# A change to a kernel

A Trainium2 kernel in Tile. Each change is traced through the code before it is run; then its result is given, and at the end why.

## The inputs

From the reference program:

~~~python
D_MODEL = 1024
BATCH = 1
SEQ = 1024
DEPTH = 2
DEC_BATCH = 8
DEC_SEQ = 8
PAST_LEN = 1024
PAGE_SIZE = 128
N_MIXERS = 2
N_NSA_LAYERS = (DEPTH + 1) // 2
N_DIFF_LAYERS = DEPTH // 2
NSA_HEADS = 16
NSA_KV_HEADS = 2
NSA_HEAD_DIM = D_MODEL // NSA_HEADS
NSA_GROUP = NSA_HEADS // NSA_KV_HEADS
CMP_BLOCK = 32
CMP_STRIDE = 16
CMP_HIDDEN = 4 * NSA_HEAD_DIM
SEL_BLOCK = 64
SEL_TOPK = 16
WINDOW = 512
NSA_IN = NSA_HEADS * NSA_HEAD_DIM + 6 * NSA_KV_HEADS * NSA_HEAD_DIM + 3 * NSA_HEADS
DIFF_HEADS = 8
DIFF_DIM = D_MODEL // (2 * DIFF_HEADS)
DIFF_IN = 3 * D_MODEL
D_FF = 4 * D_MODEL
Q_BLOCK = 128
ROPE_THETA = 10000.0
EPS = 1e-6
NEG = -1e30
FORCE = 1e6
kernel_name = "nsa_diffattn_hybrid_step"
_drawn_inputs = setup_inputs
def setup_inputs(seed: int = 0) -> dict:
    key = jax.random.key(seed)
    ks = jax.random.split(key, 24)
    nrm = jax.random.normal
    f32 = jnp.float32
    n_pages = PAST_LEN // PAGE_SIZE
    n_used = DEC_BATCH * n_pages
    n_pool = n_used + n_used // 4
    perm = jax.random.permutation(ks[0], n_pool)
    page_table = perm[:n_used].reshape(DEC_BATCH, n_pages).astype(jnp.int32)
    Hk, dh = NSA_KV_HEADS, NSA_HEAD_DIM
    return {
        "x_prompt": nrm(ks[1], (BATCH, SEQ, D_MODEL), f32),
        "x_sample": nrm(ks[2], (DEC_BATCH, DEC_SEQ, D_MODEL), f32),
        "cache_nsa_cmp": nrm(ks[3], (N_NSA_LAYERS, n_pool, PAGE_SIZE, 2, Hk, dh), f32),
        "cache_nsa_sel": nrm(ks[4], (N_NSA_LAYERS, n_pool, PAGE_SIZE, 2, Hk, dh), f32),
        "state_nsa_win": nrm(ks[5], (N_NSA_LAYERS, DEC_BATCH, min(WINDOW, PAST_LEN), 2, Hk, dh), f32),
        "cache_diff_kv": nrm(ks[6], (N_DIFF_LAYERS, n_pool, PAGE_SIZE, 2, DIFF_HEADS, 2 * DIFF_DIM), f32),
        "page_table": page_table,
        "norm_mix": 1.0 + 0.02 * nrm(ks[7], (DEPTH, D_MODEL), f32),
        "norm_mlp": 1.0 + 0.02 * nrm(ks[8], (DEPTH, D_MODEL), f32),
        "norm_final": 1.0 + 0.02 * nrm(ks[9], (D_MODEL,), f32),
        "nsa_w_in": nrm(ks[10], (N_NSA_LAYERS, D_MODEL, NSA_IN), f32) * D_MODEL ** -0.5,
        "nsa_cmp_pe": 0.1 * nrm(ks[11], (N_NSA_LAYERS, 2, CMP_BLOCK, dh), f32),
        "nsa_cmp_w1": nrm(ks[12], (N_NSA_LAYERS, 2, CMP_BLOCK * dh, CMP_HIDDEN), f32) * (CMP_BLOCK * dh) ** -0.5,
        "nsa_cmp_w2": nrm(ks[13], (N_NSA_LAYERS, 2, CMP_HIDDEN, dh), f32) * CMP_HIDDEN ** -0.5,
        "nsa_w_out": nrm(ks[14], (N_NSA_LAYERS, NSA_HEADS * dh, D_MODEL), f32) * (NSA_HEADS * dh) ** -0.5,
        "diff_w_in": nrm(ks[15], (N_DIFF_LAYERS, D_MODEL, DIFF_IN), f32) * D_MODEL ** -0.5,
        "diff_lambda": 0.1 * nrm(ks[16], (N_DIFF_LAYERS, 4, DIFF_DIM), f32),
        "diff_subnorm": 1.0 + 0.02 * nrm(ks[17], (N_DIFF_LAYERS, 2 * DIFF_DIM), f32),
        "diff_w_out": nrm(ks[18], (N_DIFF_LAYERS, D_MODEL, D_MODEL), f32) * D_MODEL ** -0.5,
        "mlp_w_up": nrm(ks[19], (DEPTH, D_MODEL, D_FF), f32) * D_MODEL ** -0.5,
        "mlp_w_down": nrm(ks[20], (DEPTH, D_FF, D_MODEL), f32) * D_FF ** -0.5,
    }
def setup_inputs(seed=0):
    import zlib
    import numpy as np
    out = dict(_drawn_inputs(seed))
    spreads = {}
    factors = {'norm_mix': 2.776, 'norm_final': 2.848, 'diff_subnorm': 7.243}
    for name, (base, spread) in spreads.items():
        noise = np.random.default_rng([zlib.crc32(name.encode()), seed]).standard_normal(out[name].shape)
        drawn = base * np.exp(spread * noise) if base else spread * noise
        out[name] = __import__('jax').numpy.asarray(drawn.astype(out[name].dtype))
    for name, factor in factors.items():
        out[name] = (out[name] * factor).astype(out[name].dtype)
    return out
~~~

## The kernel

This version passes the check below. Parts that the changes do not touch are left out, as marked.

~~~python
import math
from contextlib import ExitStack
import numpy as np
import concourse.bass as bass
import concourse.tile as tile
from concourse import mybir
F32 = mybir.dt.float32
F32R = mybir.dt.float32r
BF = mybir.dt.bfloat16
I32 = mybir.dt.int32
AF = mybir.ActivationFunctionType
OP = mybir.AluOpType
# ... lines 13 to 15 left out
T = 1088
NP = 1024
# ... lines 18 to 21 left out
TRB, SB, AVB, KTB, KTT, VTB, VLAG, WTB, PLAG, PB, SEND = 3, 3, 2, 6, 4, 4, 5, 4, 6, 4, 0.92
# ... lines 23 to 27 left out
class Pool:
    def __init__(self, pool):
        self.pool = pool
    def __call__(self, name, shape, dt=F32, bufs=None):
        if bufs is None:
# ... lines 33 to 42 left out
def run(gen):
    for _ in gen:
        pass
def stagger(gens):
    order = [(t + (i + 0.5) * d / n, k) for k, (t, d, n, _) in enumerate(gens) for i in range(n)]
    for _, k in sorted(order):
        next(gens[k][3], None)
    for g in gens:
        run(g[3])
class Step:
# ... lines 53 to 62 left out
    def pool(self, ctx, bufs=1, space=None, side=None):
        self.n_pool += 1
        kw = {"reuse_waits": "tile"} if space is None else {"space": space, "reuse_waits": "tile"}
        if side is not None:
            kw["side"] = side
        return Pool(ctx.enter_context(self.tc.tile_pool(name=f"p{self.n_pool}", bufs=bufs, **kw)))
# ... lines 69 to 81 left out
    def tr(self, out, x, n):
        return self.nc.tensor.transpose(out, x, self.ident[:n, :n])
    def rsqrt(self, pool, y, m):
# ... lines 85 to 88 left out
        for _ in range(3):
# ... lines 90 to 92 left out
    def pages(self, b):
# ... lines 94 to 97 left out
        if len(self.page_dmas) >= 12:
            with self.tc.issue_after(self.page_dmas[-12].ins):
# ... lines 100 to 107 left out
    def setup(self, ctx):
# ... lines 109 to 112 left out
        self.zq = self.dram("zq", [T, 1024])
        self.zkv = self.dram("zkv", [T, 768])
        self.zg = self.dram("zg", [64, 48])
        self.zq2 = [self.dram(f"zq2{i}", [T, 512]) for i in range(2)]
# ... lines 117 to 129 left out
        self.x_saved = self.dram("x_saved", [128, 8, T])
    def new_x(self, ctx):
        self.xT = self.pool(ctx, side="right")("xT", [128, 8, T])
    def new_w(self, ctx):
        self.wp = self.pool(ctx, bufs=2, side="right")
# ... lines 135 to 137 left out
    def new_h(self, ctx):
        hp = self.pool(ctx, side="right")
        self.hh = hp("hh", [128, 8, T], F32R)
        self.hl = hp("hl", [128, 8, T], F32R)
        self.acc = hp("acc", [128, T])
# ... lines 143 to 145 left out
    def new_o(self, ctx):
        self.op = self.pool(ctx, bufs=9)
        return [self.op("oT", [128, T]) for _ in range(8)]
# ... lines 149 to 162 left out
        ps = pp("tr", [128, 4, 128])[:, 0, 0:32]
        self.tr(ps, rows, 32)
        nc.vector.tensor_copy(self.gam.rearrange("p (l i) k -> p i l k", i=2), ps.rearrange("p (i l k) -> p i l k", i=2, l=2))
    def load_x(self, sp, pp, t, ssq):
# ... lines 167 to 175 left out
        for half in range(2):
            ks = slice(half * 4, half * 4 + 4)
            ps = pp("tr", [128, 4, 128])[:, :, :n]
            for i in range(4):
                kt = 4 * half + i
                self.tr(ps[:, i, :], xt[:n, kt * 128:(kt + 1) * 128], n)
# ... lines 182 to 193 left out
        nc.vector.tensor_reduce(ssq[:n, t:t + 1], part[:n], AX.X, OP.add)
    def feed(self, sq, gi, kt, c0, c1):
        nc = self.nc
        x = self.xT[:, kt, c0:c1]
        if gi is not None:
            g = self.gam[:, gi, kt:kt + 1]
            h = self.hh[:, kt, c0:c1]
            nc.scalar.activation(h, x, AF.Copy, scale=g)
            nc.vector.scalar_tensor_tensor(self.hl[:, kt, c0:c1], x, g, h.bitcast(F32), op0=OP.mult, op1=OP.subtract)
        a = self.acc[:, c0:c1]
        if kt == 0:
# ... lines 205 to 209 left out
        eng = nc.vector if kt == 7 else eng
# ... lines 211 to 225 left out
        ps = self.pp(tag, [128, 512], bufs=4)
# ... lines 227 to 243 left out
    def in_proj(self, w, chunks, evac, load=False):
        nc = self.nc
        with ExitStack() as ctx:
            lp, fp, sp, wp = (self.pool(ctx) for _ in range(4))
# ... lines 248 to 252 left out
            for c0, c1 in chunks:
                nw = c1 - c0
                whs, wls = [], []
                for kt in range(0, 8, 2):
                    raw = self.raw().rearrange("p (k c) -> p k c", k=2)
                    nc.sync.dma_start(raw[:, :, :nw], w[kt * 128:(kt + 2) * 128, c0:c1].rearrange("(k p) c -> p k c", p=128))
                    for i in range(2):
                        first = not load and c0 == chunks[0][0] and kt == 0
# ... lines 261 to 271 left out
                for t in range(NT) if c0 != chunks[-1][0] else (8, *range(8)):
# ... lines 273 to 279 left out
                    for kt in range(8):
                        o = ps[:n, :nw]
                        self.mm(o, self.hh[:, kt, ts], whs[kt][:, :nw], kt == 0, False)
                        self.mm(o, self.hh[:, kt, ts], wls[kt][:, :nw], False, False)
                        self.mm(o, self.hl[:, kt, ts], whs[kt][:, :nw], False, kt == 7)
                    evac(sp, t, n, c0, ps[:n, :nw])
                load = False
    def nsa_in(self):
# ... lines 288 to 293 left out
        def evac(sp, t, n, c0, ps):
            rs = slice(t * 128, t * 128 + n)
            rt = (self.r8 if c0 < 1024 else self.rn)[:n, t:t + 1]
            st = sp("st", [128, 512], bufs=3)
            w = ps.shape[-1]
            wz = min(w, 512) if c0 != 1536 else 256
            nc.scalar.activation(st[:n, :wz], ps[:, :wz], AF.Copy, scale=rt)
            tab = self.rope_t[:, t, :]
            if c0 < 1024:
                ro = sp("ro", [128, 512], bufs=3)
                self.rope(sp, ro[:n], st[:n], tab, n, 8, "")
                nc.sync.dma_start(self.zq[rs, c0:c0 + 512], ro[:n])
                with self.tc.issue_after(self.x_in.ins):
# ... lines 307 to 312 left out
            if c0 == 1024:
                self.rope(sp, st[:n, 256:384], st[:n, 256:384], tab, n, 2, "k")
                nc.sync.dma_start(flat(o_cmp[i])[lr, :], st[:n, 0:256])
                nc.sync.dma_start(flat(o_sel[i])[lr, :], st[:n, 256:512])
                nc.sync.dma_start(self.zkv[rs, 0:512], st[:n])
                return
            self.rope(sp, st[:n, 0:128], st[:n, 0:128], tab, n, 2, "k")
            self.x_in = nc.sync.dma_start(self.zkv[rs, 512:768], st[:n, 0:256])
            if 4 <= t < 8:
                nc.sync.dma_start(flat(o_win[0])[(t - 4) * 128:(t - 3) * 128, :], st[:n, 0:256])
            elif t == 8:
                ow = o_win[1][0].rearrange("b t e h d -> b t (e h d)")
                for b in range(8):
                    nc.sync.dma_start(ow[b, 504:512, :], st[b * 8:b * 8 + 8, 0:256])
# ... lines 327 to 333 left out
    def rows(self, b, e, split=False):
        nc, io = self.nc, self.io
        cache = io["cache_nsa_cmp"][0].rearrange("n (r q) e h d -> n r q e h d", q=2)
        zc = self.zkv[0:NP, 0:256].rearrange("(r q) (e x) -> r q e x", q=2, e=2)
# ... lines 338 to 357 left out
    def compress(self, keep, keep_s, side, n_side):
# ... lines 359 to 364 left out
        with ExitStack() as ctx:
            xe = [self.pool(ctx), None]
            wa = self.pool(ctx)
            wps = [self.pool(ctx, bufs=2) for _ in range(2)]
            kp, sp, xo, cp, xe[1] = (self.pool(ctx) for _ in range(5))
# ... lines 370 to 373 left out
            W, st = {}, {}
            def weights(e):
                W[e] = [[], []]
                for j in range(0, 16, 4):
                    raw = self.early.pop(("w", e, j), None)
                    if raw is None:
# ... lines 380 to 397 left out
            def gather(e, half, hs=(0, 1)):
                ns = 4 + half
                n = ns * 64
                X = st.setdefault((e, half), {})
                for h in hs:
                    xp, bufs = (xo, 2) if half else (xe[h], 1)
                    X[h] = [xp(f"x{x}", [128, 8, 322], F32R, bufs=bufs) for x in "hl"]
                    for x in X[h]:
                        self.gathered = nc.gpsimd.memset(x[:, :, n:min(n + 4, 322)].bitcast(F32), 0.0)
                if half == 0:
                    if 0 in hs:
                        pe = self.pe = sp("pe", [128, 16], bufs=2)
                        nc.sync.dma_start(pe, io["nsa_cmp_pe"][0, e].rearrange("(j q) d -> (q d) j", q=2))
                    pv = self.pe.rearrange("p (a j) -> p j a", a=2)
                    for h in hs:
                        xh, xl = X[h]
                        self.hi("a", xh[:, :, n:n + 2], pv)
                        self.lo("v", xl[:, :, n:n + 2], pv, xh[:, :, n:n + 2])
                for s in range(ns):
                    b = 4 * half + s
                    tl = self.early.get((b, e))
                    if tl is None:
                        nat = self.rows(b, e)
                        tl = cp("cp", [128, 4, 2, 2, 64], bufs=2)
                        for q in range(2):
                            self.hi("pv"[q], tl[:, :, :, q, :], nat[:, :, q, :].rearrange("p i (h d) -> p i h d", h=2))
                    cs = slice(s * 64, s * 64 + 64)
                    for h in hs:
                        ps = trp("trc", [128, 4, 128])
                        for i in range(4):
                            self.tr(ps[:, i, :], tl[:, i, h].rearrange("p q d -> p (q d)"), 128)
                        pv = ps.rearrange("p i (n j) -> p j (i n)", j=8)
                        self.hi("a", X[h][0][:, :, cs], pv)
                        self.lo("v", X[h][1][:, :, cs], pv, X[h][0][:, :, cs])
                    yield
            def hidden(e, half):
                w1h, w1l, w2h, w2l, bias = W[e]
                w = 258 if half == 0 else 320
                for h in range(2):
                    xh, xl = st[e, half][h]
# ... lines 438 to 472 left out
                    self.hi("a", kcn[e][:, 2 * half:2 * half + 2, hs], ps[:, 0:2, :])
                    if half:
                        self.hi("a", kcn[0][:64, 4, hs] if e == 0 else self.vcp[:64, hs], ps[:64, 2, :])
                    yield
            def keys():
                kr = self.natp("nat", [128, 4, 2, 128]).rearrange("p a b c -> p (a b) c")
                for i in range(5):
                    n = 128 if i < 4 else 64
                    self.rope(sp, kr[:n, i, :], kcn[0][:n, i, :], ropec, n, 2, "c")
                yield
                ps = trp("trc", [128, 4, 128])
                for i in range(4):
                    self.tr(ps[:, i, :], kr[:, i, :], 128)
                self.hi("a", kcT, ps.rearrange("p a b -> p (a b)"))
                ps = trp("trc", [128, 64])
                self.tr(ps, kr[:64, 4, :], 64)
                self.hi("a", self.kcpT, ps)
# ... lines 490 to 496 stand in the diff
            stagger(gens)
    def qk_prep(self, ps, base, hi, lo, hi2=None):
        src = ps[base:base + 64]
        self.hi("a", hi, src)
        if hi2 is not None:
            self.hi("p", hi2, hi.bitcast(F32))
        self.lo("v", lo, src, hi)
    def prompt_keys(self, kp, sp, tr):
        nc, io = self.nc, self.io
        cmN = self.cmN = kp("cmN", [128, 8, 64], BF)
        tmp = sp("qn", [128, 8, 128], bufs=1).rearrange("p a b -> p (a b)")
        nc.sync.dma_start(tmp[:, 0:512], io["c_cn"])
        nc.vector.tensor_copy(cmN.rearrange("p a b -> p (a b)"), tmp[:, 0:512])
        vis = kp("vis", [128, 1])
        nc.vector.tensor_reduce(vis, cmN[:, 0, :], AX.X, OP.max)
        nc.vector.tensor_scalar(vis, vis, 0.0, None, op0=OP.is_equal)
# ... lines 513 to 515 left out
        A, B, V = self.A, self.B, self.V = {}, {}, {0: self.vcp}
        for br in (1, 2):
            src = self.zkv[0:NP, br * 256:br * 256 + 256].rearrange("(t p) c -> p t c", p=128)
            kn = sp("qn", [128, 8, 128], bufs=1)
            nc.sync.dma_start(kn, src[:, :, 0:128])
            V[br] = kp(f"V{br}", [128, 8, 128])
            nc.sync.dma_start(V[br], src[:, :, 128:256])
            for k in range(2):
                A[br, k] = kp(f"A{br}{k}", [128, off[br] + NP], F32R)
                B[br, k] = kp(f"B{br}{k}", [128, off[br] + NP], F32R)
                nc.gpsimd.memset(B[br, k][64 - k * 64:128 - k * 64].bitcast(F32), 0.0)
            pieces = [(None, 0)] if br == 1 else []
            for q, o in pieces + [(0, off[br]), (1, off[br] + 512)]:
                if q is None:
                    ps, n = self.kcpT, 64
                else:
                    ps, n = tr([128, 512]), 512
                    for i in range(4):
                        self.tr(ps[:, i * 128:i * 128 + 128], kn[:, 4 * q + i, :], 128)
                for k in range(2):
                    ks = slice(k * 64, k * 64 + 64)
                    a = A[br, k][:, o:o + n]
                    self.qk_prep(ps, k * 64, a[ks], B[br, k][ks, o:o + n], a[64 - k * 64:128 - k * 64])
                yield
    def nsa_prompt(self, oT):
        nc, io = self.nc, self.io
        cmN, A, B, V = self.cmN, self.A, self.B, self.V
        with ExitStack() as ctx:
# ... lines 544 to 546 left out
            st = {}
            def prep(p):
                k = p // 4
                X = [(sp if p % 2 else qp)("X", [128, NP], F32R, bufs=2) for _ in range(2)]
                st[p] = X
                qn = qp("qn", [128, 8, 128])
                last = nc.sync.dma_start(qn, self.zq[0:NP, p * 128:p * 128 + 128].rearrange("(t p) c -> p t c", p=128))
                with self.tc.issue_after(last.ins):
                    nc.sync.dma_start(io["o7"][0, p, 0:504], io["state_nsa_win"][0, p, 8:512])
                for g in range(2):
                    cs = slice(g * 512, g * 512 + 512)
                    ps = trp("tr", [128, 512]) if p else Sp("S", [128, 1024])[:, 0:512]
                    for i in range(4):
                        self.tr(ps[:, i * 128:i * 128 + 128], qn[:, 4 * g + i, :], 128)
                    for s in range(2):
                        self.qk_prep(ps, s * 64, X[s][k * 64:k * 64 + 64, cs], X[s][64 - k * 64:128 - k * 64, cs])
                        yield
            def score(p, i, s):
                k = p // 4
                X = st[p][s]
# ... lines 567 to 569 left out
                P = sp("P", [128, 64 + 1024 + 640], bufs=6)
# ... lines 571 to 580 left out
                for pieces in tiles:
                    S = Sp("S", [128, 1024])
                    ops, parts = ([], []), []
                    for br, c0, c1, o in pieces:
                        a0 = c0 + (j0 * 128 if br == 2 else 0)
                        for x0, x1 in ((o, min(o + c1 - c0, 512)), (max(o, 512), o + c1 - c0)):
                            if x0 < x1:
                                ks_ = slice(a0 + x0 - o, a0 + x1 - o)
                                ops[x0 // 512].append((x0, X[:, qs], A[br, k][:, ks_]))
                                ops[x0 // 512].append((x0, X[:, qs], B[br, k][:, ks_]))
# ... lines 591 to 603 left out
                    for br, x, _ in parts:
                        nc.vector.tensor_reduce(nm[:, br:br + 1], x, AX.X, OP.max, negate=True)
                    yield
                    for br, x, c in parts:
                        nc.scalar.activation(P[:, c:c + x.shape[1]], x, AF.Exp, bias=nm[:, br:br + 1],
                                             accum_out=l[:, br:br + 1])
                    if pieces is not tiles[-1]:
# ... lines 611 to 613 left out
                for br, c0, c1 in ((0, 0, 64), (1, 64, 64 + w1), (2, 64 + w1, 64 + w1 + w2)):
                    nc.gpsimd.tensor_scalar(P[:, c0:c1], P[:, c0:c1], l[:, br:br + 1], g[:, br:br + 1],
                                            op0=OP.mult, op1=OP.mult)
                st[p, i, s] = P, w1, j0
# ... lines 618 to 621 left out
            def values(p, i):
                k = p // 4
                ks = slice(k * 64, k * 64 + 64)
                P, w1, j0 = zip(*(st[p, i, s] for s in range(2)))
# ... lines 626 to 630 left out
                PT = sp("PT", [128, 14, 2, 128], bufs=2)
                for x0 in range(-(nb % 2), nb, 2):
                    xs = range(max(x0, 0), x0 + 2)
                    ps = trp("tr", [128, 2, 2, 128])
                    for x in xs:
                        for s in range(2):
                            o = blocks[x][0]
                            last = self.tr(ps[:, x - xs[0], s], P[s][:, o:o + 128], 128)
                    self.n_p += 1
                    self.hi("va"[self.n_p % 2], PT[:, xs[0]:x0 + 2], ps[:, 0:len(xs)])
                    yield
                av = avp("av", [128, 128])
                with self.tc.issue_after(last.ins):
                    for x in range(nb - 1, -1, -1):
                        for s in range(2):
                            self.mm(av[s * 64:s * 64 + 64], blocks[x][1], PT[:, x, s], x == nb - 1, x == 0)
                yield
                nc.vector.tensor_copy(oT[p][:, i * 128:i * 128 + 128], av)
                yield
            units = [(p, i) for p in range(8) for i in (0, 7, 1, 6, 2, 5, 3, 4)]
            gens = [(-1, 1, 4, prep(0))] + [(8 * p + 0.5, 7, 4, prep(p + 1)) for p in range(7)]
            for u, (p, i) in enumerate(units):
                ng = (i + 1 + min(i + 1, 5) + 2) // 2
                gens.append((u, 1, 4 if i < 3 else 8, scores(p, i)))
                gens.append((u + 1.2, 1.2, ng + 2, values(p, i)))
            stagger(gens)
    def out_proj(self, w, oT, gi, last=None):
        nc = self.nc
        with ExitStack() as ctx:
            sps = [self.pool(ctx, bufs=n) for n in (KA, 8 - KA)]
            oh, ol = [], []
            def split(k0, k1):
                for kt in range(k0, k1):
                    oh.append(sps[kt // KA]("oh", [128, T], F32R))
                    ol.append(self.op("oT", [128, T], F32R))
                    for c0, c1 in CH:
                        self.hi("a", oh[kt][:, c0:c1], oT[kt][:, c0:c1])
                        self.lo("p" if c0 == 512 else "v", ol[kt][:, c0:c1], oT[kt][:, c0:c1], oh[kt][:, c0:c1])
            def sq():
                return nc.vector, self.pp("up", [128, 512], bufs=4)
            def part(o, k0, k1, c0, c1):
                for kt in range(k0, k1):
                    self.mm(o, wh[:, kt], oh[kt][:, c0:c1], kt == 0, False)
                    self.mm(o, wh[:, kt], ol[kt][:, c0:c1], False, False)
                    self.mm(o, wl[:, kt], oh[kt][:, c0:c1], False, kt == 7)
            split(0, KA)
            for dt in range(8):
                wh, wl = self.weights(w[:, dt * 128:dt * 128 + 128])
                os = [self.pp("dn", [128, 512], bufs=4)[:, :c1 - c0] for c0, c1 in CH] if dt == 0 else []
                if dt == 0:
                    for o, (c0, c1) in zip(os, CH):
                        part(o, 0, KA, c0, c1)
                    if last is not None:
                        last(self.pool(ctx), lambda: self.pp("up", [128, 512], bufs=4))
# ... lines 685 to 715 left out
    def sample_begin(self, kp, pp, tag):
# ... lines 717 to 719 left out
        with self.tc.issue_after(self.gathered.ins):
# ... lines 721 to 726 left out
        with self.tc.issue_after(self.gathered.ins):
            nc.gpsimd.memset(Q, 0.0)
        qn = self.wp("ur", [128, 8, 128]).rearrange("p a b -> p (a b)")[0:64]
        nc.sync.dma_start(qn, self.zq[NP:T, :])
# ... lines 731 to 743 left out
        nc.sync.dma_start(kvn, self.zkv[NP:T, 256:768].rearrange("t (r c) -> t r c", r=2))
        KN = self.KN = kp("KN", [128, 2, 64])
        ps = pp(tag, [128, 2, 64], bufs=2)
# ... lines 747 to 750 left out
        ps = pp(tag, [128, 8, 64], bufs=2)
# ... lines 752 to 757 left out
        nc.vector.tensor_reduce(m8, ps[:, :, 0:63], AX.X, OP.max)
# ... lines 759 to 762 left out
        nc.vector.tensor_reduce(l8, pc, AX.X, OP.add)
# ... lines 764 to 774 left out
        ps = pp(tag, [128, 8, 16], bufs=2)
# ... lines 776 to 780 left out
        ps = pp(tag, [128, 8, 16], bufs=2)
# ... lines 782 to 787 left out
        nc.vector.tensor_reduce(st8[:, 2], v, AX.X, OP.min)
        nc.vector.tensor_tensor(d14, v, st8[:, 2].unsqueeze(2).to_broadcast([128, 8, 14]), OP.is_equal)
        nc.vector.tensor_tensor(d14, d14, ji, OP.mult)
        nc.vector.tensor_reduce(st8[:, 3], d14, AX.X, OP.max)
# ... lines 792 to 798 left out
    def nsa_sample(self, oT, side, n_side):
        nc, io = self.nc, self.io
        winb, gr, Q, kvn, KN, PC, drop = self.winb, self.gr, self.Q, self.kvn, self.KN, self.PC, self.drop
        with ExitStack() as ctx:
# ... lines 803 to 806 left out
            def tr(shape):
                nonlocal n_tr
                n_tr += 1
                return trs[n_tr % 3 > 0]("tr", shape)
            cache = io["cache_nsa_sel"][0].rearrange("n p e h d -> n p (e h d)")
            win = io["state_nsa_win"][0].rearrange("b (t p) e h d -> b p t (e h d)", p=128)
            st = {}
            def scores(b):
                P = sp("P", [128, 1664], bufs=3)
                ml = sp("ml", [128, 4], bufs=3)
                kvs = []
                st[b] = P, kvs
# ... lines 819 to 821 left out
                for br, c in ((0, 1024), (1, 1600)):
                    nc.vector.tensor_tensor(P[:, c:c + 64], o[:, br], self.s_new[:, b], OP.add)
                yield
                for g in (2, 0, 1):
# ... lines 826 to 835 left out
                    KT = sp("KT", [128, 512], bufs=3)
                    self.hi("a", KT, ps)
                    yield
                    S = Sp("S", [128, 512])
                    self.mm(S, Q[:, b], KT, True, g < 2)
                    if g < 2:
                        nc.vector.tensor_tensor(P[:, g * 512:g * 512 + 512].rearrange("p (s k) -> p s k", k=64),
                                                S.rearrange("p (s k) -> p s k", k=64),
                                                drop[:, b, 8 * g:8 * g + 8].unsqueeze(2).to_broadcast([128, 8, 64]), OP.add)
                    else:
                        self.mm(S[:, 0:8], self.identb, winb, False, True)
                        self.hi("a", P[:, 1088:1600], S)
                    for x, c0, c1 in ((1, 1088, 1664),) if g == 2 else ((0, 0, 1088),) if g == 1 else ():
                        nc.vector.tensor_reduce(ml[:, x:x + 1], P[:, c0:c1], AX.X, OP.max, negate=True)
                        nc.scalar.activation(P[:, c0:c1], P[:, c0:c1], AF.Exp, bias=ml[:, x:x + 1],
                                             accum_out=ml[:, 2 + x:3 + x])
                        nc.vector.reciprocal(ml[:, 2 + x:3 + x], ml[:, 2 + x:3 + x])
                        nc.gpsimd.tensor_scalar(P[:, c0:c1], P[:, c0:c1], ml[:, 2 + x:3 + x], gr[:, b, 1 + x:2 + x],
                                                op0=OP.mult, op1=OP.mult)
                    yield
            def values(b):
                P, (win_kv, kv0, kv1) = st[b]
# ... lines 858 to 863 left out
                for g, part in enumerate(new + full):
                    nk = 128 if g else 64
                    ps = tr([128, 4, 128])
                    for x, (c, _) in enumerate(part):
                        self.tr(ps[:nk, x], P[:, c:c + nk], 128)
                    PT = sp("PT", [128, 4, 128], bufs=4)
                    self.hi("av"[g % 2], PT[:nk, 0:len(part)], ps[:nk, 0:len(part)])
                    yield
                    ops = [(v, PT[:nk, x]) for x, (_, v) in enumerate(part)]
# ... lines 873 to 880 left out
                c0 = NP + b * 8
                for k in range(2):
                    src = av[k * 64:k * 64 + 64].rearrange("d (p s t) -> d s p t", s=2, t=8)
                    for s in range(2):
                        for i in range(4):
                            self.hi("av"[s], oT[4 * k + i][s * 64:s * 64 + 64, c0:c0 + 8], src[:, s, i])
            stagger([(b, 1, 7, scores(b)) for b in range(8)] + [(b + 1.5, 1, 8, values(b)) for b in range(8)]
                    + [(3, 5, n_side, side(sp, tr))])
    def mlp(self, l, gi=None, out=False):
# ... lines 890 to 892 left out
        with ExitStack() as ctx:
            ep, sp = self.pool(ctx), self.pools(ctx)
            rb = ep("rb", [128, T])
# ... lines 896 to 904 left out
            def up(f):
                wh, wl = self.weights(wu[:, f * 128:f * 128 + 128])
                uh = sp("xh", [128, T], F32R, bufs=3)
                ul = sp("xl", [128, T], F32R, bufs=3)
                for c0, c1 in CH:
                    w = c1 - c0
                    ps = pp("up", [128, 512], bufs=4)
                    for kt in range(8):
                        self.mm(ps[:, :w], wh[:, kt], hh[:, kt, c0:c1], kt == 0, False)
                        self.mm(ps[:, :w], wh[:, kt], hl[:, kt, c0:c1], False, False)
                        self.mm(ps[:, :w], wl[:, kt], hh[:, kt, c0:c1], False, kt == 7)
# ... lines 916 to 972 left out
    def diff_in(self):
        nc, io = self.nc, self.io
        okv = [o.rearrange("l b t e h d -> (l b t) e (h d)") for o in (io["o8"], io["o9"])]
        def evac(sp, t, n, c0, ps):
# ... lines 977 to 979 left out
            st = sp("st", [128, 512], bufs=3)
            nc.scalar.activation(st[:n], ps, AF.Copy, scale=(self.r8 if c0 < 1024 else self.rn)[:n, t:t + 1])
            i, lr = (0, rs) if t < 8 else (1, slice(0, 64))
            if c0 >= 2048:
                nc.sync.dma_start(okv[i][lr, 1, c0 - 2048:c0 - 1536], st[:n])
                return
            ro = sp("ro", [128, 512], bufs=3)
            self.rope(sp, ro[:n], st[:n], self.rope_t[:, t, :], n, 8, "")
# ... lines 988 to 992 left out
    def diff_lambda(self, kp, sp):
# ... lines 994 to 996 left out
        nc.sync.dma_start(self.fsub, io["diff_subnorm"].rearrange("l e -> e l"))
        nc.vector.tensor_scalar(self.fsub, self.fsub, 1.0 - LAM_INIT, None, op0=OP.mult)
        lf = sp("WT", [128, 4, 128], bufs=WTB)[:, :, 0:64]
        nc.sync.dma_start(lf, io["diff_lambda"].to_broadcast([128, 4, 64]))
        e = kp("le", [128, 2])
        nc.vector.tensor_tensor(lf[:, 0::2, :], lf[:, 0::2, :], lf[:, 1::2, :], OP.mult)
        nc.vector.tensor_reduce(e, lf[:, 0::2, :], AX.X, OP.add)
        nc.scalar.activation(e, e, AF.Exp)
        nc.vector.tensor_tensor(self.nlam, e[:, 1:2], e[:, 0:1], OP.subtract)
        nc.vector.tensor_scalar(self.nlam, self.nlam, -LAM_INIT, None, op0=OP.add)
    def rms(self, sp, ssq):
        m = sp("sm", list(ssq.shape), bufs=2)
        self.nc.vector.tensor_scalar(m, ssq, 1.0 / 128, EPS, op0=OP.mult, op1=OP.add)
        y = sp("sy", list(ssq.shape), bufs=2)
        self.rsqrt(sp, y, m)
        return y
# ... lines 1013 to 1019 stand in the diff
            m = max(t + d for t, d, _, _ in sample)
            n *= SEND
            stagger(prompt + [(t * n / m, d * n / m, k, g) for t, d, k, g in sample])
    def diff_prompt(self, oT):
        nc, io = self.nc, self.io
        kp, sp, pp = self.dp["late"], self.dp["prompt"], self.pp
        fac = kp("fac", [128, 2])
        kv = io["o8"][0, 0].rearrange("(t p) e h d -> p t e h d", p=128)
# ... lines 1028 to 1043 stand in the diff
                    nc.gpsimd.memset(B[c][64 - c * 64:128 - c * 64].bitcast(F32), 0.0)
            V = sp("V", [128, 8, 128], bufs=2)
            kn, qn = (self.dp["kn"]("kn", [128, 8, 128], bufs=2) for _ in range(2))
            nc.sync.dma_start(kn, kv[:, :, 0, h])
            nc.sync.dma_start(qn, self.zq2[h // 4][0:NP, h % 4 * 128:h % 4 * 128 + 128].rearrange("(t p) c -> p t c", p=128))
            nc.sync.dma_start(V, kv[:, :, 1, h])
            st[h] = (X, A, B, V, self.res("hssq", [128, 8], bufs=2))
            for g in range(2):
                cs = slice(g * 512, g * 512 + 512)
                for src in (kn, qn):
                    ps = tr()
                    for i in range(4):
                        self.tr(ps[:, i * 128:i * 128 + 128], src[:, 4 * g + i, :], 128)
                    for c in range(2):
                        r0, r1 = slice(c * 64, c * 64 + 64), slice(64 - c * 64, 128 - c * 64)
                        if src is kn:
                            self.qk_prep(ps, c * 64, A[c][r0, cs], B[c][r0, cs], A[c][r1, cs])
                        else:
                            self.qk_prep(ps, c * 64, X[c][r0, cs], X[c][r1, cs])
                        yield
        def scores(h, i):
            X, A, B = st[h][0:3]
# ... lines 1066 to 1070 left out
            P = []
            for c in range(2):
                P.append(sp("P", [128, 1024], bufs=PB))
                for n, (b0, b1) in enumerate(banks):
                    S = pp("S", [128, 512], bufs=SB)
                    o = S[:, 0:b1 - b0]
                    self.mm(o, X[c][:, qs], A[c][:, b0:b1], True, False)
                    self.mm(o, X[c][:, qs], B[c][:, b0:b1], False, b1 < w)
                    if b1 == w:
                        self.mm(S[:, w - 128 - b0:w - b0], self.identb, self.masks[:, 0, :], False, True)
                    nc.vector.tensor_reduce(nm[:, n, c:c + 1], o, AX.X, OP.max, negate=True)
                    nc.scalar.activation(P[c][:, b0:b1], o, AF.Exp, bias=nm[:, n, c:c + 1], accum_out=l[:, n, c:c + 1])
# ... lines 1083 to 1096 left out
            for n, (b0, b1) in enumerate(banks):
                nc.gpsimd.tensor_scalar(P[0][:, b0:b1], P[0][:, b0:b1], e[:, n, 0:1], 0.0, op0=OP.mult, op1=OP.add)
                nc.vector.scalar_tensor_tensor(P[0][:, b0:b1], P[1][:, b0:b1], e[:, n, 1:2], P[0][:, b0:b1],
                                               op0=OP.mult, op1=OP.add)
            st[h, i] = P[0]
            yield
        def values(h, i):
            V, ssq = st[h][3:]
            W = st[h, i]
# ... lines 1106 to 1116 left out
                self.mm(av, WT[j // 4][:, j % 4], V[:, j], j == 0, j == i)
                if j % 4 == 3:
                    yield
            nc.vector.tensor_copy(oT[h][:, i * 128:i * 128 + 128], av)
            sq = sp("sq", [128, 128], bufs=2)
            nc.scalar.activation(sq, av, AF.Square, accum_out=ssq[:, i:i + 1])
            yield
        def fin(h, sp=sp, tr=tr):
            oh = oT[h][:, 0:NP].rearrange("p (i e) -> p i e", i=8)
            y = self.rms(sp, st[h][4])
            for g in range(2):
                gs = slice(4 * g, 4 * g + 4)
                nc.gpsimd.tensor_tensor(oh[:, gs], oh[:, gs], y[:, gs].unsqueeze(2).to_broadcast([128, 4, 128]), OP.mult)
            yield
            for g in range(2):
                ps = tr()
                for i in range(4):
# ... lines 1134 to 1140 stand in the diff
                gens.append((t + 2, 40, 8, prep(h + 1)))
            for i in (7, 0, 6, 1, 5, 2, 4, 3):
                gens.append((t, i + 2, 3 if i < 4 else 5, scores(h, i)))
                gens.append((t + i + PLAG, i + 2, 6, values(h, i)))
                t += i + 2
            if h < 7:
                gens.append((t + FLAG, 4, 3, fin(h)))
        self.last = lambda sp, tr: run(fin(7, sp, tr))
        return gens
    def diff_sample(self, oT):
        nc, io = self.nc, self.io
        cache = io["cache_diff_kv"][0].rearrange("n p e h d -> n p e (h d)")
        new = io["o9"][0].rearrange("b t e h d -> (b t) e (h d)")
        kp, sp, pp = self.dp["const"], self.dp["sample"], self.pp
        kt_pool, KT_pool = self.dp["kt"], self.dp["KT"]
        self.sample_consts(kp)
        oS = kp("oS", [128, 512])
# ... lines 1158 to 1163 left out
        st = {}
        def tr():
            return self.trp("tr", [128, 512], bufs=TRB)
        def begin():
            nc.vector.scalar_tensor_tensor(fac, self.s_comp[:, 1:2], self.nlam, self.s_comp[:, 0:1],
                                           op0=OP.mult, op1=OP.add)
            qn = kt_pool("kt", [64, 1024], bufs=KTB)
            for i in range(2):
                nc.sync.dma_start(qn[:, i * 512:i * 512 + 512], self.zq2[i][NP:T, :])
            kn = kt_pool("kt", [64, 1024], bufs=KTB)
            nc.sync.dma_start(kn, new[:, 0])
            nc.sync.dma_start(VN[0:64], new[:, 1])
            nc.gpsimd.memset(VN[64:128], 0.0)
            for x in PN:
                nc.gpsimd.memset(x[64:128], 0.0)
            for dst, src in ((qT, qn), (KN, kn)):
                ps = tr()
                for h in range(8):
                    self.tr(ps[:, h * 64:h * 64 + 64], src[:, h * 128:h * 128 + 128], 64)
                self.hi("a", dst, ps)
            for j in range(2):
                nc.gpsimd.memset(Qz[j], 0.0)
            yield
        def cluster(c, KT=None, P=None):
# ... lines 1188 to 1190 left out
            if KT is not None:
                o = tr()[:, 0:320]
                with ExitStack() as order:
                    order.enter_context(self.tc.high_priority())
                    for par in (1, 0):
                        for q in (3, 2, 1, 0):
                            h, qs = 2 * q + par, slice(32 * q, 32 * q + 32)
                            x = nc.tensor.matmul(o[qs, 0:256], Q[:, h], KT[2 * par + h // 4][:, h % 4 // 2, :],
                                                 start=par == 1, stop=g > 0 and par == 0)
                            if first is None:
                                first = x
                                order.enter_context(self.tc.issue_after(first.ins))
                            if g == 0:
                                self.mm(o[qs, 256:320], Q[:, h], KN[:, h * 64:h * 64 + 64], False, par == 0)
            n = 2 * (c - VLAG)
            if n >= 0:
                b1, pg = n // 8, n % 8
                P1, m, PT = st[b1]
# ... lines 1209 to 1217 left out
                with ExitStack() as order:
                    if first is not None:
                        order.enter_context(self.tc.issue_after(first.ins))
                    order.enter_context(self.tc.high_priority())
                    for i, v in enumerate(vs):
                        w = PT[(pg + i) // 4]
# ... lines 1224 to 1227 left out
            if KT is not None:
                self.hi("a", P[:, g * 256:g * 256 + 256], o[:, 0:256])
                if g == 0:
                    nc.vector.tensor_tensor(P[:, 1024:1088], o[:, 256:320], self.s_new[:, b], OP.add)
# ... lines 1232 to 1245 left out
        def unit(b):
            Q = Qz[b % 2]
            for c in range(2):
                for par in range(2):
                    rs = slice(c * 64, c * 64 + 64)
                    x = par * 16 + c * 8
                    src = qT[rs].rearrange("p (h a b t) -> p h a b t", h=4, a=2, b=8)[:, :, par, b, :]
                    self.hi("p", Q[rs, par::2, x:x + 8], src)
            P = sp("Ps", [128, 1088], bufs=2)
            yield
            for g in range(4):
                kt = [kt_pool("kt", [128, 1024], bufs=KTB) for _ in range(2)]
                for i in range(2):
                    self.page_dma(kt[i], self.page(cache, b, 2 * g + i).rearrange("n p e x -> (n p) e x")[:, 0, :])
                KT = []
                for par in range(2):
                    for h in (par, par + 4):
                        KT.append(KT_pool("KT", [128, 2, 256], bufs=KTT))
# ... lines 1264 to 1272 stand in the diff
            m = sp("m", [128, 4], bufs=3)
            nc.vector.tensor_reduce(m[:, 0:1], P, AX.X, OP.max, negate=True)
# ... lines 1275 to 1292 stand in the diff
        def end():
            sq = kt_pool("kt", [128, 1024], bufs=KTB)
            nc.scalar.activation(sq[:, 0:512], oS, AF.Square)
            ps = tr()
            for i in range(4):
                self.mm(ps[:, i:i + 1], sq[:, i * 128:i * 128 + 128], self.ones[:, 0:1])
            y = self.rms(sp, ps[:, 0:4])
            ps = tr()
            for i in range(4):
                dg = KT_pool("KT", [128, 2, 256], bufs=KTT)[:, 0, 0:128]
                nc.vector.tensor_scalar(dg, self.ident, y[:, i:i + 1], None, op0=OP.mult)
                self.mm(ps[:, i * 128:i * 128 + 128], self.ones, dg)
            for h in range(8):
# ... lines 1306 to 1313 stand in the diff
        self.setup(ctx)
        cw = ExitStack()
        self.new_w(cw)
        cx = ExitStack()
        with ExitStack() as c1:
            keep = self.pool(c1)
            with ExitStack() as c2:
                self.natp = self.pool(c2, bufs=4, side="right")
                with ExitStack() as c3:
                    self.new_h(c3)
                    self.nsa_in()
                keep_s = self.pool(c2, side="right")
                self.compress(keep, keep_s, lambda pp, tag: self.sample_begin(keep_s, pp, tag), 6)
                oT = self.new_o(c1)
                ck = ExitStack()
                kp = self.pool(ck)
                self.nsa_sample(oT, lambda sp, tr: self.prompt_keys(kp, sp, tr), 6)
            self.nsa_prompt(oT)
            ck.close()
            self.new_x(cx)
            self.new_h(cx)
            cp = ExitStack()
            self.new_pp(cp, ("dn", "up"))
            self.out_proj(io["nsa_w_out"][0], oT, 1)
        self.mlp(0, gi=2)
        cp.close()
        self.diff_in()
        cx.close()
        cw.close()
# ... lines 1343 to 1351 stand in the diff
def constants():
    f = np.float32
    i = np.arange(128)
    r, c = i[:, None], i[None, :]
    t = lambda m: np.where(m, f(NEG), f(0))
    mats = np.concatenate([np.eye(128, dtype=f), t(c > r), t(c <= r)], 1).astype(f)
    def rope(pos):
        inv = (10000.0 ** (-np.arange(32) / 32)).astype(f)
        ang = (pos.astype(f)[:, None] * inv[None, :]).astype(f).astype(np.float64)
        cos, sin = np.cos(ang).astype(f), np.sin(ang).astype(f)
        return np.concatenate([cos, cos, -sin, sin], 1)
    pos = np.zeros((NT, 128), np.int64)
    for k in range(8):
        pos[k] = 128 * k + i
    pos[8] = 1024 + i % 8
    rp = np.stack([rope(p) for p in pos], 1)
    ropec = rope(16 * (i % 64))
# ... lines 1369 to 1391 left out
def kernel(**inputs):
# ... lines 1393 to 1404 left out
    with tile.TileContext(nc, schedule_with_timeline_sim=True) as tc:
        with ExitStack() as ctx:
            Step(tc, io).run(ctx)
    r = run_bass_kernel_spmd(nc, [arrays], core_ids=[0])
    return tuple(r.results[0][f"out_{i}_dram"] for i in range(len(_OUTS)))
~~~

## The check

Each version is built for the chip and then run in the instruction-level simulator with its race detector on. The run must end, and the outputs must be finite and agree with the reference within bounds. A version can fail by a data race, a semaphore race, a deadlock, NaN or inf, wrong values, a read of memory that it has not written, or a refusal by the build. The simulator fills memory that was never written with NaN and refuses most reads of bytes that still belong to an earlier tile. Tile gives a tile its slot at its first write; tiles of one tag take their slots in the order in which the code first writes them, while other ready work may be reordered; a deadlock over slots is found when the kernel is built.

## Change 1, to the kernel above

~~~diff
--- before.py
+++ after.py
@@ -490,7 +490,9 @@
             gens = [(-1.1, 0.5, 5, weights(0)), (1, 1, 5, weights(1)), (2.1, 0.3, 2, keys()), (3.0, 0.6, n_side, side(trp, "trc"))]
             for u, (e, half) in enumerate(((0, 0), (0, 1), (1, 0), (1, 1))):
                 if u == 0:
-                    gens += [(-1, 0.9, 4, gather(0, 0, (0,))), (-0.1, 0.5, 4, gather(0, 0, (1,)))]
+                    with self.tc.high_priority():
+                        run(gather(0, 0, (0,)))
+                    gens += [(-0.1, 0.5, 4, gather(0, 0, (1,)))]
                 else:
                     gens.append((u - 1, 1, 4 + half, gather(e, half)))
                 gens.append((u, 1, 20, hidden(e, half)))
@@ -1013,7 +1015,7 @@
     def diff_attn(self, oT):
         with ExitStack() as ctx:
             self.pp, self.trp = (self.pool(ctx, space=PSUM) for _ in range(2))
-            self.dp = {name: self.pool(ctx) for name in ("const", "KT", "prompt", "late", "kt", "kn", "sample")}
+            self.dp = {name: self.pool(ctx) for name in ("const", "KT", "kt", "sample", "prompt", "late", "kn", "keys")}
             prompt = self.diff_prompt(oT)
             sample = self.diff_sample(oT)
             n = max(t + d for t, d, _, _ in prompt)
@@ -1028,16 +1030,16 @@
         st = {}
         def tr():
             return self.trp("tr", [128, 512], bufs=TRB)
-        Bs = [[kp("B00", [128, NP], F32R), self.op("oT", [128, T], F32R)[:, 0:NP]],
-              [kp("B10", [128, NP], F32R), kp("B11", [128, NP], F32R)]]
+        Bs = [[kp("B00", [128, NP], F32R), kp("B01", [128, NP], F32R)],
+              [kp("B10", [128, NP], F32R), self.op("oT", [128, T], F32R)[:, 0:NP]]]
         def begin():
             self.diff_lambda(kp, sp)
             nc.vector.memset(fac[:, 0:1], 1.0)
             nc.vector.tensor_copy(fac[:, 1:2], self.nlam)
             yield
         def prep(h):
-            X = [sp("X", [128, NP], F32R, bufs=4) for _ in range(2)]
-            A = [sp("A", [128, NP], F32R, bufs=4) for _ in range(2)]
+            X = [self.dp["keys"]("X", [128, NP], F32R, bufs=4) for _ in range(2)]
+            A = [self.dp["keys"]("A", [128, NP], F32R, bufs=4) for _ in range(2)]
             B = Bs[h % 2]
             for c in range(2):
                 if h < 2:
@@ -1134,7 +1136,9 @@
                     self.tr(ps[:, i * 128:i * 128 + 128], oh[:, 4 * g + i], 128)
                 nc.scalar.activation(oT[h][:, g * 512:g * 512 + 512], ps, AF.Copy, scale=self.fsub)
                 yield
-        gens = [(-2, 2, 8, prep(0)), (-0.8, 0.1, 1, begin())]
+        with self.tc.high_priority():
+            run(prep(0))
+        gens = [(-0.8, 0.1, 1, begin())]
         t = 0
         for h in range(8):
             if h < 7:
@@ -1264,9 +1268,11 @@
                         ps = tr()
                         for n, x in enumerate((h, h + 2)):
                             for i in range(2):
-                                self.tr(ps[:, n * 256 + i * 128:n * 256 + i * 128 + 128],
-                                        kt[i][:, x * 128:x * 128 + 128], 128)
+                                last = self.tr(ps[:, n * 256 + i * 128:n * 256 + i * 128 + 128],
+                                               kt[i][:, x * 128:x * 128 + 128], 128)
                         self.hi("va"[h // 4], KT[-1].rearrange("p a b -> p (a b)"), ps)
+                        if b > 0 and g == 0 and len(KT) == 4:
+                            turn(b - 1, last)
                         yield
                 cluster(4 * b + g, KT, P)
                 yield
@@ -1275,18 +1281,22 @@
             nc.scalar.activation(P, P, AF.Exp, bias=m[:, 0:1], accum_out=m[:, 1:2])
             nc.vector.reciprocal(m[:, 2:3], m[:, 1:2])
             nc.vector.tensor_tensor(m[:, 3:4], m[:, 2:3], fac, OP.mult)
+            st[b] = P, m, []
             yield
-            PT = []
-            st[b] = P, m, PT
+        def turn(b, after):
+            P, m, PT = st[b]
             for c0 in (0, 512, 1024):
                 n, k = (128, 4) if c0 < 1024 else (64, 1)
                 ps = tr()
                 PT.append(sp("PT", [128, 512], bufs=3) if c0 < 1024 else PN[b % 2])
-                for i in range(k):
-                    self.tr(ps[:n, i * 128:i * 128 + 128], P[:, c0 + i * 128:c0 + i * 128 + n], 128)
+                with ExitStack() as order:
+                    if after is not None:
+                        order.enter_context(self.tc.issue_after(after.ins))
+                    for i in range(k):
+                        self.tr(ps[:n, i * 128:i * 128 + 128], P[:, c0 + i * 128:c0 + i * 128 + n], 128)
                 self.hi("a", PT[-1][:n, 0:k * 128], ps[:n, :k * 128])
-                yield
         def tail():
+            turn(7, None)
             for c in range(32, 32 + VLAG):
                 cluster(c)
                 yield
@@ -1306,8 +1316,8 @@
                 cs = slice(h * 64, h * 64 + 64)
                 nc.vector.scalar_tensor_tensor(oT[h][:, NP:T], oS[:, cs], self.fsub, ps[:, cs], op0=OP.mult, op1=OP.mult)
             yield
-        gens = [(-0.02, 0.01, 1, begin()), (8, 1, VLAG, tail()), (9.1, 0.1, 1, end())]
-        gens += [(b, 1, 25, unit(b)) for b in range(8)]
+        gens = [(0.05, 0.01, 1, begin()), (8.1, 1, VLAG, tail()), (9.1, 0.1, 1, end())]
+        gens += [(b + 0.1, 1, 22, unit(b)) for b in range(8)]
         return gens
     def run(self, ctx):
         nc, io = self.nc, self.io
@@ -1343,9 +1353,9 @@
         with ExitStack() as c1:
             oT = self.new_o(c1)
             self.diff_attn(oT)
+            self.new_h(ctx)
+            self.new_w(ctx)
             self.new_x(ctx)
-            self.new_w(ctx)
-            self.new_h(ctx)
             self.new_pp(ctx, ("dn", "up"))
             self.out_proj(io["diff_w_out"][0], oT, 3, self.last)
         self.mlp(1, out=True)
~~~

### Trace

1. The hunks, in order.
 - `compress`: `gather(0, 0, (0,))` leaves `gens` and is traced first, under `high_priority`. It touches tags `xh`/`xl`, `pe`, `trc`.
 - `diff_attn`: the pools are reordered and a `keys` pool is added.
 - `diff_prompt`: the spare `oT`-tag tile moves from `Bs[0][1]` to `Bs[1][1]`, and `X`/`A` move to `keys`.
 - `prep(0)` is run at once under `high_priority`.
 - `unit`: the transposes of `P` into `PT`/`PN` move to `turn(b)`. It is called in `unit(b+1)` after the fourth `KT` of g = 0, or at the start of `tail`.
 - Sample schedule times change, and `unit` has 22 steps instead of 25.
 - `run`: `new_h`, `new_w`, `new_x` replace x, w, h.

2. Gather. Does it read a name that a later generator sets? Its code names `st`, `xe`, `xo`, `cp`, `sp`, `trp`, all made before `gens`, and it sets `self.pe`. The second half, `gather(0,0,(1,))`, starts at -0.1 and reads `self.pe`, which is still set earlier. `W` is read only by `hidden`. `weights(0)` at -1.1 with 0.5 duration ends at -0.6, before `hidden` at 0. `self.gathered` is rewritten by later gathers, so `sample_begin` at 3.0 finds one. The bodies of `rows` and `weights` are partly left out. In the printed part, weights consume already loaded `raw` tiles or new ones without using anything of `gather`, so gather waiting for a slot does not hold them back. No cycle appears.

3. Pools and space. `X` and `A` are 4 slots of 4096 bytes each, so 32 KiB leaves `prompt` and enters `keys`. `late` held B00, B10, B11 and now holds B00, B01, B10, all `[128, NP]`. The sum is the same. The right-side pools are the same three in another order, created after `diff_attn` has closed its context and all put on `ctx`, so that sum is also unchanged. Each later tile is still fetched through `self.hh`, `self.xT`, `self.wp`, which are set before `out_proj`.

4. Ninth `oT` slot. `new_o` gives 9 buffers: 8 outputs plus `Bs[1][1]`. It is first written by the memset in `prep(1)` (h < 2), around t = 4.5. `oT[0]` is first written by `values(0,7)` near t = 7 or later. Nine tiles, nine slots, so no tile waits. The B half-planes: `B[c][64-64c : 128-64c]` is zeroed, and `B[c][r0]` is written by `qk_prep` for both g, so 128 partitions by 1024 columns are all written. Only `[:, 0:NP]` is used. In `out_proj`, `ol[0]` now waits for head 7's scores rather than head 6's. Those scores do not depend on `ol`, and `ol[1]` can take `oT[0]`'s slot once its `lo` is done. Even `last` (fin(7)) needs only `oT[7]`, `hssq` and `fsub`. That wait always ends.

5. `prep(0)` early. Names: `kv`, `Bs`, `st`, `tr`, `self.res`, `self.dp["kn"]`, with `self.pp` and `self.trp` set on the first line of `diff_attn`. The DRAM sources `o8` and `zq2` are written in `diff_in`, traced earlier. High priority alters ranking among ready instructions, and the tracked DRAM accesses still order the loads. `fsub` and `nlam` come from `diff_lambda` in `begin`, which `prep` does not read. The yields number 2·2·2 = 8, all consumed by `run`. `prep(1)` starts at 2 with 8 steps over 40 and its last entry is at 39.5, while head 1 starts at t = 44.

6. Does the sample `begin` still see `nlam`? Prompt `begin` sorts at -0.8 + 0.05 = -0.75. Heads take 44 each, so n is about 350 to 365; with SEND 0.92 and m = 9.2, one sample unit is about 35. Sample `begin` is at 0.055·35 ≈ 1.9, after -0.75. `unit(0)` first runs at (0.1 + 0.5/22)·35 ≈ 4.3, after `qT`, `KN`, `Qz`, `VN` and `PN` are written.

7. Count the unit's yields: 1 after `P`, 4·(4+1) = 20, and 1 after `st[b] = P, m, []`, total 22. The 22nd `next` sets `st[b]`, at b + 0.1 + 21.5/22 = b + 1.077. `unit(b+1)` starts at b + 1.123. `tail` first runs at 8.2, `unit(7)` ends at 8.077, `tail`'s fifth step is at 9.0, and `end` is at 9.15. All in order.

8. Is `PT` filled before `cluster` takes it? With VLAG = 5, n = 2(c-5). First trip: c = 4 gives n < 0, and c = 5 gives b1 = 0, pg = 0. `turn(0)` is traced in `unit(1)`, g = 0, before `cluster(4)`. Middle: `turn(3)` precedes `cluster(16)` (n = 22, b1 = 2, pg = 6), and `cluster(17)` is the first with b1 = 3. Last: `turn(7, None)` precedes `cluster(32)` (b1 = 6, pg = 6), and `cluster(33)`..`cluster(36)` use b1 = 7, pg 0 to 6.

9. `PT` slots, bufs = 3. When `turn(b)` runs, `cluster(4b+4)` still needs `PT[1]` of b-1. `PT[0]` of b-1 was last indexed at pg 2, 3, in `cluster(4b+2)`, already traced. So b-1 holds slots 0, 1; `turn(b)` takes 2 and then 0; slot 1 stays until `cluster(4b+4)`. No tile waits on a later reader. The line `PT.append(... PN[b % 2])` takes the buffer of b-2, whose clusters ended at 4b, and `self.hi("a", PT[-1]...)` rewrites only its rows 0:64. Rows 64:128 keep the zeros of `begin`.

10. `Ps` slots, bufs = 2. `P` of b is now read until `turn(b)`, while `P` of b+1 is first written in `cluster(4b+4)`, in the other slot. `P` of b+2 comes at `cluster(4b+8)`, after `turn(b)`. Could `cluster` overwrite `P1` before its transpose? Its first use of `st[b]` is `cluster(4b+5)`, after `turn(b)`. `cluster` only unpacks `P1`, and its place relative to other clusters has not moved. `m` with bufs = 3 is likewise at an unchanged distance.

11. PSUM and order edges. `turn` makes three `tr` tiles with TRB = 3, each evacuated by `self.hi("a", PT[-1]...)` before the next in code. `issue_after(last)` points to an earlier PE transpose that reads only `kt`, never `P` or `PT`. So the edge goes backward, and `cluster`'s `o` comes after. Its high priority does not put it ahead in tag order, and `turn` needs nothing from it. Banks: SB 3 + AVB 2 + TRB 3 = 8, as the Trainium skill's PSUM page has it. The 64-column piece transposes `P[:, 1024:1088]` to `ps[:64]`, and only `[:n, 0:k*128]` is copied.

12. Weighing. The riskiest new access is `cluster` reading `PT` that another unit's `turn` fills. It is closed by `if b > 0 and g == 0 and len(KT) == 4: turn(b - 1, last)` standing before `cluster(4 * b + g, KT, P)`. The remaining doubt is scheduler behaviour under high priority and left-out lines of `cluster` and `rows`. No printed line leads to a failure, so the forecast is a pass.

Verdict before the run: it passes the check (chance of passing: 86 in 100).

### Result

The version passed the check. It also gave the right result on a Trainium2 chip.

## Why change 1 passed

A near version read memory that it had not written, or went out of bounds:

~~~text
RuntimeError: Attempt to read data for sbuf tensor qT_22787 (id: 1604) accessed memory that's potentially conflicting with
  - wh_22024 (line 34, 
~~~

From that version to this one:

~~~diff
--- before.py
+++ after.py
@@ -1317,6 +1317,6 @@
                 nc.vector.scalar_tensor_tensor(oT[h][:, NP:T], oS[:, cs], self.fsub, ps[:, cs], op0=OP.mult, op1=OP.mult)
             yield
-        gens = [(0.05, 0.01, 1, begin()), (8, 1, VLAG, tail()), (9.1, 0.1, 1, end())]
-        gens += [(b, 1, 22, unit(b)) for b in range(8)]
+        gens = [(0.05, 0.01, 1, begin()), (8.1, 1, VLAG, tail()), (9.1, 0.1, 1, end())]
+        gens += [(b + 0.1, 1, 22, unit(b)) for b in range(8)]
         return gens
     def run(self, ctx):
~~~

The change moves the sample `begin` from -0.02 to 0.05, so the units must move with it. `stagger` places step i at t + (i + 0.5)·d/n, and scaling all sample times by one factor keeps their order. Here `begin()` lands at 0.05 + 0.005 = 0.055. `unit(0)` takes its first step at 0.1 + 0.5/22 ≈ 0.123, so `self.hi("a", dst, ps)` has written `qT` before `src = qT[rs]...` reads it.

In the near version the lines were `(b, 1, 22, unit(b))` and the same `begin()`. The first unit step fell at 0.5/22 ≈ 0.023, before 0.055. The unit's reads of `qT` were then traced ahead of its only printed write. The message names exactly that: a read of `qT_22787` on bytes that still conflict with the older tile `wh_22024`. Tile orders a read after writes already traced, not after later ones. That rule follows from the code and the Tile model; the message confirms the symptom.

Moving `unit` by 0.1, and `tail` from 8 to 8.1, also keeps `tail` (first step 8.2) behind the last step of `unit(7)` (8.077), which sets the `st[7]` that `turn(7, None)` reads.

The trace in hindsight. The forecast was right. Step 6 decided it: 0.055 against (0.1 + 0.5/22) ≈ 0.123 is the ordering that the near version lacked. Step 12 put the greatest risk on `PT` instead, although its order holds as steps 7 to 9 recount.

One false detail, step 4: "`oT[0]` is first written by `values(0,7)` near t = 7 or later". That generator starts at 0 + 7 + PLAG = 13 and copies only on its fifth step, at 19.75; `values(0,0)` starts at 9 + 0 + PLAG = 15 and copies on its second step, at 15.5, so it makes the first write. The slot count of nine is unaffected.

Steps 2 and 10 rested partly on left-out lines of `weights`, `rows` and `cluster`. The pass settles the build doubts about high priority and slots, and the chip run gave the right result.

To carry over. When generators are interleaved by computed times and one start is moved, recompute t + (i + 0.5)·d/n for the step i in which each producer writes and for the step in which each consumer first reads, and check that every tile's write is traced before its first read.
